# A change to a kernel

A Trainium2 kernel in raw Bass. Each change is traced through the code before it is run; then its result is given, and at the end why.

## The inputs

From the reference program:

~~~python
D_MODEL = 1024
BATCH = 1
SEQ = 256
DEPTH = 1
HEAD_DIM = 64
N_HEADS = D_MODEL // HEAD_DIM
MOBA_HEADS = N_HEADS // 2
DIL_HEADS = N_HEADS - MOBA_HEADS
MOBA_WIDTH = MOBA_HEADS * HEAD_DIM
DIL_WIDTH = DIL_HEADS * HEAD_DIM
MIX_WIDTH = MOBA_WIDTH + DIL_WIDTH
IN_WIDTH = 3 * MIX_WIDTH
MOBA_BLOCK = 256
MOBA_TOPK = 3
MOBA_Q_CHUNK = 32
DIL_PAIRS = ((128, 1), (512, 4), (2048, 16))
DIL_BLOCK = 128
REL_BUCKETS = 32
REL_MAX_EXACT = 16
REL_MAX_DIST = 2048
PEER_HEADS = 8
PEER_N_KEYS = 128
PEER_N_EXPERTS = PEER_N_KEYS * PEER_N_KEYS
PEER_TOPK = 16
PEER_DK = 128
PEER_CHUNK = 128
DEEPNORM_ALPHA = (2 * DEPTH) ** 0.25
DEEPNORM_BETA = (8 * DEPTH) ** -0.25
LN_EPS = 1e-5
NEG_INF = -1e30
kernel_name = "hybrid_moba_dilated_peer_block"
_drawn_inputs = setup_inputs
def setup_inputs(seed: int = 0) -> dict:
    key = jax.random.key(seed)
    ks = jax.random.split(key, 17)
    f32 = jnp.float32
    def nrm(k, shape, s):
        return jax.random.normal(k, shape, f32) * s
    beta = DEEPNORM_BETA
    col_scale = jnp.concatenate([
        jnp.ones((2 * MOBA_WIDTH,), f32), jnp.full((MOBA_WIDTH,), beta, f32),
        jnp.ones((2 * DIL_WIDTH,), f32), jnp.full((DIL_WIDTH,), beta, f32)])
    return {
        "x": nrm(ks[0], (BATCH, SEQ, D_MODEL), 1.0),
        "c": nrm(ks[1], (BATCH, D_MODEL), 1.0),
        "w_ada": nrm(ks[2], (DEPTH, D_MODEL, 6 * D_MODEL), 0.2 * D_MODEL ** -0.5),
        "b_ada": nrm(ks[3], (DEPTH, 6 * D_MODEL), 0.01),
        "w_in": nrm(ks[4], (DEPTH, D_MODEL, IN_WIDTH), D_MODEL ** -0.5) * col_scale,
        "rel_bias": nrm(ks[5], (N_HEADS, REL_BUCKETS), 0.2),
        "gn_moba": 1.0 + nrm(ks[6], (DEPTH, MOBA_WIDTH), 0.02),
        "gn_dil": 1.0 + nrm(ks[7], (DEPTH, DIL_WIDTH), 0.02),
        "w_out": nrm(ks[8], (DEPTH, MIX_WIDTH, D_MODEL), beta * MIX_WIDTH ** -0.5),
        "ln1_g": 1.0 + nrm(ks[9], (DEPTH, D_MODEL), 0.02),
        "ln1_b": nrm(ks[10], (DEPTH, D_MODEL), 0.02),
        "w_q_peer": nrm(ks[11], (DEPTH, D_MODEL, PEER_HEADS * PEER_DK), D_MODEL ** -0.5),
        "sub_keys": nrm(ks[12], (DEPTH, 2, PEER_N_KEYS, PEER_DK // 2), (PEER_DK // 2) ** -0.5),
        "peer_u": nrm(ks[13], (DEPTH, PEER_N_EXPERTS, D_MODEL), beta * D_MODEL ** -0.5),
        "peer_v": nrm(ks[14], (DEPTH, PEER_N_EXPERTS, D_MODEL), beta),
        "ln2_g": 1.0 + nrm(ks[15], (DEPTH, D_MODEL), 0.02),
        "ln2_b": nrm(ks[16], (DEPTH, D_MODEL), 0.02),
    }
def setup_inputs(seed=0):
    import zlib
    import numpy as np
    out = dict(_drawn_inputs(seed))
    spreads = {}
    factors = {'gn_moba': 11.416, 'gn_dil': 12.071, 'ln2_g': 8.351, 'ln2_b': 8.225}
    for name, (base, spread) in spreads.items():
        noise = np.random.default_rng([zlib.crc32(name.encode()), seed]).standard_normal(out[name].shape)
        drawn = base * np.exp(spread * noise) if base else spread * noise
        out[name] = __import__('jax').numpy.asarray(drawn.astype(out[name].dtype))
    for name, factor in factors.items():
        out[name] = (out[name] * factor).astype(out[name].dtype)
    return out
~~~

## The kernel

This version passes the check below. Parts that the changes do not touch are left out, as marked.

~~~python
import math
from contextlib import ExitStack
import numpy as np
import concourse.bass as bass
from concourse import mybir
F32 = mybir.dt.float32
I32 = mybir.dt.int32
U32 = mybir.dt.uint32
ALU = mybir.AluOpType
ACT = mybir.ActivationFunctionType
AX = mybir.AxisListType
P = 128
D = 1024
T = 256
NT = T // P
KC = D // P
HD = 64
NH = 16
CH = 512
BUCKETS = 32
ROW = 384
MASKED = -1e30
ALPHA = 2.0 ** 0.25
EPS = 1e-5
SCALE = HD ** -0.5
PH = 8
NK = 128
TOPK = 16
SLOTS = PH * TOPK
PAIR = 2 * TOPK
TURNS = SLOTS // PAIR
RING = 8
WRING = 4
TAKEN = -3e38
DIAGS = 4
PIECES = 12
EXP_PIECE = 7
STREAM = [("ada", 0), ("ada", 2), ("in", 0), ("ada", 1), ("ada", 3), ("in", 1), ("ada", 4), ("ada", 5), ("ada", 6), ("in", 2),
          ("in", 3), ("in", 4), ("ada", 7), ("ada", 8), ("in", 5), ("ada", 9), ("ada", 10), ("out", 1), ("out", 0), ("q", 0),
          ("ada", 11), ("q", 1)]
LN_PLACE, MOD_PLACE = 4, 5
W_PLACES = [0, 1, LN_PLACE, 2, 3, MOD_PLACE, 3, 1, 2, 0, 3, LN_PLACE, 1, 2, 1, 3, 2, LN_PLACE, 2, 3, 1]
W_ROUND = [W_PLACES[:n].count(place) for n, place in enumerate(W_PLACES)]
W_ORDER = [0, 2, 1, 3, 4, 5, 6, 7, 8, 9, 10, 11]
NARROW = [6, 7, 0, 1, 2, 3]
WIDE = [4, 5] + NARROW
WIDE_FROM = 36
G1, SH2, SC2, G2 = range(4)
UNITS = [(0, 0, 0, 0), (0, 0, 1, 0), (0, 1, 0, 0), (0, 1, 1, 0), (1, 1, 0, 0), (1, 1, 0, 1), (1, 1, 1, 0), (1, 1, 1, 1),
         (1, 0, 0, 0), (1, 0, 0, 1), (1, 0, 1, 0), (1, 0, 1, 1)]
FIRST = (0, 1)
PLAN = (
    [("wsum", 0), ("bias",), ("modp", 0), ("qkz", 0, 0), ("qkz", 0, 1), ("qkz", 1, 0), ("qkz", 1, 1), ("wsum", 2), ("modc", 0), ("qkh", 0, 0), ("qkh", 0, 1), ("wsum", 1), ("modp", 1),
     ("qkh", 1, 0), ("wsum", 3), ("modc", 1), ("qkh", 1, 1), ("qk", 0, 0), ("qk", 0, 1), ("qk", 1, 0), ("qk", 1, 1), ("wsum", 4)]
    + [("tflip", j) for j in range(8)]
    + [("wsum", 5), ("wsum", 6), ("S", 0), ("S", 1), ("v", 0, 0), ("Tr", 0), ("Tr", 1), ("wsum", 7), ("qk", 2, 0), ("PV", 0), ("PV", 1),
       ("modrow", 0), ("madd", 0), ("modrow", 1), ("madd", 1), ("qk", 2, 1), ("yT", 0, 0), ("modrow", 2), ("wsum", 8), ("madd", 2),
       ("qk", 3, 0), ("modrow", 3), ("madd", 3), ("qk", 3, 1), ("wsum", 9), ("S", 2), ("S", 3), ("modrow", 4), ("madd", 4),
       ("v", 1, 0), ("wsum", 10), ("Tr", 2), ("Tr", 3), ("modrow", 5), ("wo", 0, 0, 1), ("madd", 5), ("PV", 2), ("PV", 3), ("ny", 0),
       ("wo", 0, 0, 0), ("yT", 0, 1), ("xa", 0), ("modrow", 6), ("wo", 0, 1, 1), ("wo", 0, 1, 0), ("rows2",), ("madd", 6), ("ln1a", 0),
       ("v", 1, 1), ("ln1b", 0), ("hT", 0, 0), ("hT", 0, 1), ("S", 4), ("S", 5), ("q", 0, 0), ("Tr", 4),
       ("s", 0, 0, 0), ("s", 0, 0, 1), ("Tr", 5), ("q", 0, 1), ("s", 0, 1, 0), ("s", 0, 1, 1), ("PV", 4), ("PV", 5), ("v", 0, 1)]
)
PLAN = PLAN[:-3] + [("piece", 0, j) for j in range(PIECES)] + [("free", 1)] + PLAN[-3:] + [("free", 2), ("wsum", 11), ("modrow", 7), ("madd", 7), ("free", 3)]
HEAD1 = [(0,), (1, 2), (3,), (4, 5), (6,), (7,), (8,), (9, 10), (11,)]
BESIDE = {
    1: [("S", 6), ("S", 7)], 3: [("Tr", 6), ("Tr", 7)], 5: [("PV", 6), ("PV", 7)], 7: [("yT", 1, 1)],
    8: [("S", 8), ("S", 9)], 10: [("Tr", 8), ("Tr", 9)], 12: [("PV", 8), ("PV", 9)],
    15: [("S", 10), ("S", 11)], 17: [("Tr", 10), ("Tr", 11)], 19: [("PV", 10), ("PV", 11)], 20: [("ny", 1)], 21: [("yT", 1, 0)],
    22: [("wo", 1, 1, 1)], 24: [("wo", 1, 1, 0)], 25: [("xa", 1)], 26: [("wo", 1, 0, 1)], 28: [("wo", 1, 0, 0)], 29: [("free", 4), ("ln1a", 1)],
    31: [("ln1b", 1)], 32: [("q", 0, 2)], 34: [("s", 0, 2, 0)], 35: [("s", 0, 2, 1)], 37: [("hT", 1, 0)], 38: [("hT", 1, 1)],
    44: [("q", 0, 3)], 46: [("s", 0, 3, 0)], 47: [("s", 0, 3, 1)], 48: [("x1", 0)], 52: [("q", 1, 2)], 56: [("x1", 1)],
    60: [("q", 1, 3)], 68: [("q", 1, 0)], 76: [("q", 1, 1)],
} | {84 + 2 * i + z: [("s", 1, i, z)] for i in range(4) for z in range(2)}
def gather_steps(i):
    turn, s = divmod(i, TOPK)
    out = [("dot", i)]
    if i < len(HEAD1):
        out += [("piece", 1, j) for j in HEAD1[i]]
    head, j = divmod(i - TOPK // 2, TOPK)
    if head >= 0 and head + 2 < NT * PH and j < PIECES:
        out += [("piece", head + 2, j)]
    out += BESIDE.get(i, [])
    if i >= SLOTS:
        out += {SLOTS + 3: [("ln2a", 0)], SLOTS + 7: [("ln2b", 0)], SLOTS + 10: [("ln2c", 0, n) for n in range(2)]}.get(i, [])
    return out + [("slot", i)]
PLAN += [step for i in range(NT * SLOTS) for step in gather_steps(i)]
PLAN += [("ln2a", 1), ("ln2b", 1), ("ln2c", 1, 0), ("ln2c", 1, 1)]
CHUNK = {key: n for n, key in enumerate(STREAM)}
STEP_BANKS = 6
NO_FILL = ("qkz", "qkh", "modp", "ny", "xa", "rows2", "ln1a", "ln1b", "x1", "piece", "madd", "wsum", "free", "dot", "slot", "ln2a", "ln2b", "ln2c")
FILLS = [s for s in PLAN if s[0] not in NO_FILL]
LATE = [("wo", 0, 1, n) for n in range(2)]
PLACE = {s: (n % STEP_BANKS, n // STEP_BANKS) for n, s in enumerate(s for s in FILLS if s not in LATE)}
PLACE |= {s: (STEP_BANKS + n % 2, n // 2) for n, s in enumerate(LATE)}
RING_AT = [(NARROW[i % len(NARROW)] if i < WIDE_FROM else WIDE[(i - WIDE_FROM) % RING]) for i in range(NT * SLOTS)]
RING_ROUND = [RING_AT[:i].count(r) for i, r in enumerate(RING_AT)]
RING_BEFORE = [max((j for j in range(i) if RING_AT[j] == r), default=None) for i, r in enumerate(RING_AT)]
def unit_heads(u):
    t, g, par, half = UNITS[u]
    b0, n = (0, 4) if t == 0 else (2 * half, 2)
    return b0, n, 8 * g + 4 * par + b0
class Steps:
    def __init__(self, eng, sem):
        self.eng, self.sem, self.n = eng, sem, 0
    def then(self, ins):
        ins.then_inc(self.sem, 1)
        self.n = self.n + 1
    def settle(self):
        self.eng.wait_ge(self.sem, self.n)
def build(nc, A, out):
    ctx = ExitStack()
    with ctx:
        def sb(name, shape, dt=F32):
            return ctx.enter_context(nc.sbuf_tensor(name, shape, dt))
        def sem(name):
            return ctx.enter_context(nc.semaphore(name))
        ring = sb("ring", [P, RING, 2 * D])
        wring = ring[:].rearrange("p r c -> p (r c)").rearrange("p (w k n) -> p w k n", w=WRING, k=KC)
        xT_y = sb("xT_y", [P, KC * T])
        xT = xT_y[:].rearrange("p (k t) -> p k t", k=KC)
        y = xT_y[:].rearrange("p (t c) -> p t c", t=NT)
        hT_yT = sb("hT_yT", [P, KC * T])
        hT = hT_yT[:].rearrange("p (k t) -> p k t", k=KC)
        x = sb("x", [P, NT, D])
        QT_h2T = sb("QT_h2T", [P, KC * T])
        QT = QT_h2T[:].rearrange("p (b t) -> p b t", b=KC)
        h2T = [part.rearrange("p (k c) -> p k c", k=KC) for part in (xT_y[:, 0:D], QT_h2T[:, D:2 * D])]
        KT_qT = sb("KT_qT", [P, KC * T])
        KT = KT_qT[:].rearrange("p (b t) -> p b t", b=KC)
        qT = KT_qT[:].rearrange("p (t h c) -> p t h c", t=NT, h=PH)
        V_x1 = sb("V_x1", [P, NT, D])
        H_s = sb("H_s", [P, NH * T])
        hankel = H_s[:].rearrange("p (h k) -> p h k", h=NH)
        yT = [part.rearrange("p (k c) -> p k c", k=KC) for part in (H_s[:, D:2 * D], hT_yT[:, 0:D])]
        scores = H_s[:].rearrange("p (t h z n) -> p t h z n", t=NT, h=PH, z=2)
        T_h2 = sb("T_h2", [P, NH * T])
        toep = T_h2[:].rearrange("p (h k) -> p h k", h=NH)
# ... lines 139 to 143 left out
        places = [wring[:, n] for n in range(WRING)] + [tile[:].rearrange("p r (k n) -> p (r k) n", n=CH) for tile in (lnw, mod)]
        ln1 = H_s[:, NT * D:].rearrange("p (r c) -> p r c", r=2)
        halves = {"high": (T_h2[:, NT * D:], H_s[:, NT * D:])}
        acc = sb("acc", [P, 4, CH])
        probs = sb("probs", [P, 4 * CH])
# ... lines 149 to 162 left out
        badac = sb("badac", [P, 2 * KC])
        modc = sb("modc", [P, 2 * KC])
        gn = sb("gn", [P, KC])
        skT = sb("skT", [P, NK])
        epsc = sb("epsc", [P, 1])
# ... lines 168 to 193 left out
        bank = [ctx.enter_context(nc.psum_tensor(f"bank{i}", [P, CH], F32))[:] for i in range(8)]
# ... lines 195 to 197 left out
        c_in, badac_in, bias_in, xT_in, consts_in, x_in, rows_in, ln1_in, gnsk_in = (sem(n) for n in (
            "c_in", "badac_in", "bias_in", "xT_in", "consts_in", "x_in", "rows_in", "ln1_in", "gnsk_in"))
# ... lines 200 to 211 left out
        slot_in = [sem(f"slot_in{i}") for i in range(RING)]
        ring_free, slot_done = sem("ring_free"), sem("slot_done")
        dots_ready, diag_ready = sem("dots_ready"), sem("diag_ready")
        f_taken, out_ready, out_done = sem("f_taken"), sem("out_ready"), sem("out_done")
        def tile_sum(t):
            return (bank[STEP_BANKS:], bank[:2])[t]
        def filled(eng, step):
            b, n = PLACE[step]
            eng.wait_ge(bank_full[b], n + 1)
            return bank[b]
        def freed(step):
            return bank_free[PLACE[step][0]]
        def settle_bank(eng, step):
            b, n = PLACE[step]
            eng.wait_ge(bank_free[b], n + 1)
        def arrived(eng, n, z):
            eng.wait_ge(w_in[W_PLACES[n]][z], 16 * (W_ROUND[n] + 1))
        def chunk(eng, key):
            n = CHUNK[key]
            arrived(eng, n, 0)
            arrived(eng, n, 1)
            return places[W_PLACES[n]]
        def query_weights(eng, t, i):
            if t == 0 and i < 2:
                return lambda k, w=chunk(eng, ("q", 0)): w[:, k, :]
            part = "low" if i < 2 else "high"
            eng.wait_ge(wq_in[part], 32)
            w = [half.rearrange("p (k n) -> p k n", n=CH) for half in halves[part]]
            return lambda k: w[k // (KC // 2)][:, k % (KC // 2), :]
        def query_T(t, i):
            return qT_first[i] if t == 0 and i < 2 else qT[:, t, 2 * i:2 * i + 2]
        def summed(eng, c):
            eng.wait_ge(acc_ready, W_ORDER.index(c) + 1)
        block = ctx.enter_context(nc.Block())
        @block.sync
        def _(sp):
            sp.dma_start(cin[:], A["c"]).then_inc(c_in, 16)
            def load(key, halves=(0, 1)):
                n = CHUNK[key]
                src = A["w"][n].rearrange("p (k n) -> p k n", k=KC)
                for z in halves:
                    half = slice(KC // 2 * z, KC // 2 * (z + 1))
                    sp.dma_start(places[W_PLACES[n]][:, half], src[:, half]).then_inc(w_in[W_PLACES[n]][z], 16)
            load(("ada", 0))
            load(("ada", 2))
            sp.dma_start(xT, A["xT"].rearrange("p (k t) -> p k t", k=KC)).then_inc(xT_in, 16)
            load(("in", 0), (0,))
            load(("ada", 1))
            load(("ada", 3))
            load(("in", 1), (0,))
            load(("in", 0), (1,))
            load(("in", 1), (1,))
            summed(sp, 2)
            summed(sp, 3)
            load(("ada", 4))
            load(("ada", 5))
            load(("ada", 6))
            load(("in", 2))
            summed(sp, 4)
            load(("in", 3))
            filled(sp, ("qk", 0, 1))
            load(("in", 4))
            summed(sp, 5)
            load(("ada", 7))
            filled(sp, ("qk", 1, 1))
            sp.dma_start(mod[:].rearrange("p r c -> p (r c)"), A["b_ada_r"].broadcast_to([P, 4 * D])).then_inc(rows_in, 16)
            summed(sp, 6)
            load(("ada", 8))
            summed(sp, 7)
            load(("in", 5))
            sp.dma_start(x[:], A["x"].rearrange("(t p) c -> p t c", p=P)).then_inc(x_in, 16)
            sp.dma_start(gn[:], A["gn"]).then_inc(gnsk_in, 16)
            sp.dma_start(skT[:], A["skT"]).then_inc(gnsk_in, 16)
            filled(sp, ("qk", 2, 1))
            load(("ada", 9))
            filled(sp, ("tflip", 7))
            sp.dma_start(ln1.rearrange("p r c -> p (r c)"), A["ln"][:, 0:2 * D].broadcast_to([P, 2 * D])).then_inc(ln1_in, 16)
            summed(sp, 8)
            load(("ada", 10))
            filled(sp, ("qk", 3, 1))
            load(("out", 1))
            summed(sp, 10)
            load(("out", 0))
            load(("q", 0))
            filled(sp, ("v", 1, 1))
            load(("ada", 11))
            def load_half(part, z):
                n = CHUNK[("q", 1 if part == "high" else 0)]
                sp.dma_start(halves[part][z], A["w"][n, :, 2 * D * z:2 * D * z + 2 * D]).then_inc(wq_in[part], 16)
            sp.wait_ge(rows2_ready, 1)
            load_half("high", 1)
            settle_bank(sp, ("S", 7))
            load_half("high", 0)
            filled(sp, ("PV", len(UNITS) - 1))
            load_half("low", 0)
            for g in range(2):
                filled(sp, ("wo", 1, g, 1))
            sp.dma_start(lnw[:].rearrange("p r c -> p (r c)"), A["ln"].broadcast_to([P, 4 * D])).then_inc(lnw_in, 16)
            filled(sp, ("yT", 1, 0))
            filled(sp, ("yT", 1, 1))
            sp.wait_ge(sq_ready, 2)
            filled(sp, ("q", 0, 3))
            load_half("low", 1)
            for t in range(NT):
                for n in range(2):
                    half = slice(CH * n, CH * n + CH)
                    sp.wait_ge(out_ready, 2 * t + n + 1)
                    sp.dma_start(out[0, P * t:P * t + P, half], V_x1[:, t, half]).then_inc(out_done, 16)
            sp.wait_ge(out_done, 16 * 2 * NT)
        @block.tensor
        def _(pe):
            def open_bank(step):
                b, n = PLACE[step]
                if n:
                    pe.wait_ge(bank_free[b], n)
                return bank[b], bank_full[b]
            def product(dst, lhs, rhs, n=KC):
                for k in range(n):
                    last = nc.tensor.matmul(dst, lhs(k), rhs(k), start=(k == 0), stop=(k == n - 1))
                return last
            def slot(i):
                t, s = divmod(i, SLOTS)
                pe.wait_ge(diag_ready, i + 1)
                for n in range(2):
                    last = nc.tensor.matmul(tile_sum(t)[n], diag[:, i % DIAGS, :],
                                            ring[:, RING_AT[i], D + CH * n:D + CH * n + CH],
                                            start=(s == 0), stop=(s == SLOTS - 1))
                last.then_inc(slot_done, 1)
            def column_sums(dst, c):
                summed(pe, c)
                for j in range(4):
                    last = nc.tensor.matmul(dst[:, 4 * c + j:4 * c + j + 1], acc[:, c, P * j:P * j + P], ones[:, 0:1], start=True, stop=True)
                return last
            def projection(dst, c, i, parts):
                n = CHUNK[("in", (0, 1, 3, 4)[c])]
                w = places[W_PLACES[n]]
                for j in range(2):
                    for k in range(KC // 2 * parts[0], KC // 2 * (parts[-1] + 1)):
                        if i == 0 and j == 0 and k % (KC // 2) == 0:
                            arrived(pe, n, 2 * k // KC)
                        if c == 0 and i == 0 and j == 0:
                            pe.wait_ge(hT_ready, k + 1)
                        last = nc.tensor.matmul(dst[:, T * j:T * j + T], w[:, k, P * (2 * i + j):P * (2 * i + j) + P],
                                                hT[:, k, :], start=(k == 0 and c >= 2), stop=(k == KC - 1 and (j == 1 or c >= 2)))
                return last
            for step in PLAN:
                kind = step[0]
                if kind == "slot":
                    i = step[1]
                    if i == 0:
                        for late in LATE:
                            settle_bank(pe, late)
                    if i == SLOTS:
                        for b in range(2):
                            pe.wait_ge(bank_free[b], sum(1 for place in PLACE.values() if place[0] == b))
                    slot(i)
                if kind == "modp":
                    pe.wait_ge(set_ready, 1)
                    column_sums(open_bank(("modc", step[1]))[0], step[1])
                if kind == "qkz":
                    pe.wait_ge(set_ready, 1)
                    nc.tensor.matmul(open_bank(("qk",) + step[1:])[0], nought[:, 0:P], nought, start=True, stop=False)
                if kind == "qkh":
                    projection(bank[PLACE[("qk",) + step[1:]][0]], *step[1:], (0,))
                if kind in NO_FILL:
# ... lines 377 to 383 left out
                elif kind == "qk":
                    c, i = step[1:]
                    projection(dst, c, i, (1,) if c < 2 else (0, 1)).then_inc(full, 1)
                elif kind == "v":
                    g, t = step[1:]
                    w = chunk(pe, ("in", 2 + 3 * g))
                    product(dst[:], lambda k: hT[:, k, P * t:P * t + P], lambda k: w[:, k, :]).then_inc(full, 1)
                elif kind == "tflip":
                    pe.wait_ge(consts_in, 16)
# ... lines 393 to 398 left out
                elif kind == "S":
                    t, g, par, half = UNITS[step[1]]
                    b0, n, _ = unit_heads(step[1])
                    for i in range(2):
                        settle_bank(pe, ("qk", 2 * g, i))
                        settle_bank(pe, ("qk", 2 * g + 1, i))
                    r = slice(HD * par, HD * par + HD)
                    keys = P * (t + 1)
# ... lines 407 to 409 left out
                    last.then_inc(full, 1)
                elif kind == "Tr":
                    pe.wait_ge(exp_ready, step[1] + 1)
                    pe.wait_ge(consts_in, 16)
                    for j in range(4):
                        last = nc.tensor.transpose(dst[:, P * j:P * j + P], prob[:, step[1] % 2, P * j:P * j + P], ident)
                    last.then_inc(full, 1)
                elif kind == "PV":
                    t, g, par, half = UNITS[step[1]]
                    b0, n, _ = unit_heads(step[1])
                    settle_bank(pe, ("Tr", step[1]))
                    for tt in range(t + 1):
                        settle_bank(pe, ("v", g, tt))
# ... lines 423 to 428 left out
                    last.then_inc(full, 1)
                elif kind == "yT":
                    t, g = step[1:]
                    for u, unit in enumerate(UNITS):
                        if unit[:2] == (t, g):
                            settle_bank(pe, ("PV", u))
                    for j in range(4):
                        last = nc.tensor.transpose(dst[:, P * j:P * j + P], y[:, t, P * (4 * g + j):P * (4 * g + j) + P], ident)
                    last.then_inc(full, 1)
                elif kind == "wo":
                    t, g, n = step[1:]
                    w = chunk(pe, ("out", n))
                    settle_bank(pe, ("yT", t, g))
                    product(dst[:], lambda k: yT[t][:, KC // 2 * g + k, :], lambda k: w[:, KC // 2 * g + k, :], KC // 2).then_inc(full, 1)
                elif kind == "hT":
                    t, i = step[1:]
                    pe.wait_ge(h2_ready, t + 1)
                    for j in range(4):
                        last = nc.tensor.transpose(dst[:, P * j:P * j + P], h2[t][:, P * (4 * i + j):P * (4 * i + j) + P], ident)
                    last.then_inc(full, 1)
                elif kind == "q":
                    t, i = step[1:]
                    w = query_weights(pe, t, i)
                    settle_bank(pe, ("hT", t, 0))
                    settle_bank(pe, ("hT", t, 1))
                    for j in range(2):
                        c = P * (2 * (i % 2) + j)
                        last = product(dst[:, P * j:P * j + P], lambda k: w(k)[:, c:c + P], lambda k: h2T[t][:, k, :])
                    last.then_inc(full, 1)
                elif kind == "s":
                    t, i, z = step[1:]
                    pe.wait_ge(gnsk_in, 32)
                    settle_bank(pe, ("q", t, i))
                    r = slice(HD * z, HD * z + HD)
                    for j in range(2):
                        last = nc.tensor.matmul(dst[:, P * j:P * j + P], query_T(t, i)[r, j, :], skT[r, :], start=True, stop=True)
                    last.then_inc(full, 1)
        @block.scalar
        def _(act):
            own = Steps(act, act_step)
            nc.scalar.dma_start(badac[:], A["b_ada_c"]).then_inc(badac_in, 16)
            for name, dst in (("relT", relT[:]), ("onehot", onehot), ("maskrow", maskrow)):
                nc.scalar.dma_start(dst, A[name]).then_inc(bias_in, 16)
            nc.scalar.dma_start(consts[:], A["consts"]).then_inc(consts_in, 16)
            act.wait_ge(set_ready, 1)
            act.wait_ge(c_in, 16)
            nc.scalar.activation(ctanh[:], cin[:], ACT.Tanh, scale=0.5).then_inc(tanh_ready, 1)
            settle_bank(act, ("bias",))
            nc.scalar.dma_start(A["scratch"], biasrow).then_inc(biasrow_out, 16)
            act.wait_ge(biasrow_out, 16)
            shifts = bass.AP(A["scratch"].tensor, 0, [[1, P], [ROW, NH], [1, T]])
            nc.scalar.dma_start(hankel, shifts).then_inc(hankel_in, 16)
            def route_exp(head):
                act.wait_ge(best_ready, head + 1)
                nc.scalar.activation(bexp[:], bdiff[:], ACT.Exp, accum_out=bsum[:, 0:1]).then_inc(bexp_ready, 1)
            def weigh(i):
                r = i % PAIR
                act.wait_ge(dots_ready, i + 1)
                own.then(nc.scalar.activation(gel[:, r:r + 1], pre[:, r:r + 1], ACT.Gelu))
                if i % TOPK == 0:
                    act.wait_ge(g_ready, i // TOPK + 1)
                own.settle()
                own.then(nc.scalar.mul(weight[:, r:r + 1], gel[:, r:r + 1], g_all[:, i:i + 1]))
                own.settle()
                if i >= DIAGS:
                    act.wait_ge(slot_done, i - DIAGS + 1)
                nc.scalar.mul(diag[:, i % DIAGS, :], ident, weight[:, r:r + 1]).then_inc(diag_ready, 1)
            def load_sqrt():
                own.settle()
                own.then(nc.scalar.activation(spare[:], epsc[:], ACT.Sqrt))
            def evacuate(step, dst, src):
                nc.scalar.copy(dst, src).then_inc(freed(step), 1)
            def deviation(i, z):
                load_sqrt()
                act.wait_ge(mean_ready, i + 1)
                own.settle()
                own.then(nc.scalar.activation(junk[:], z, ACT.Square, bias=lnst[:, i, 2:3], accum_out=lnst[:, i, 3:4]))
                own.settle()
                nc.scalar.activation(lnst[:, i, 4:5], lnst[:, i, 3:4], ACT.Sqrt, bias=epsc[:], scale=1.0 / D).then_inc(std_ready, 1)
            for step in PLAN:
                kind = step[0]
                if kind == "tflip":
                    src = filled(act, step)
                    evacuate(step, T_h2[:, CH * step[1]:CH * step[1] + CH], src[:])
                elif kind == "qk":
                    c, i = step[1:]
                    dst = (QT, KT)[c % 2][:, 4 * (c // 2) + 2 * i:4 * (c // 2) + 2 * i + 2, :]
                    evacuate(step, dst, filled(act, step)[:].rearrange("p (j t) -> p j t", j=2))
                elif kind == "v":
                    g, t = step[1:]
                    evacuate(step, V_x1[:, t, CH * g:CH * g + CH], filled(act, step)[:])
                elif kind == "S":
                    t = UNITS[step[1]][0]
                    _, n, _ = unit_heads(step[1])
                    keys = P * (t + 1)
                    act.wait_ge(negmax_ready, step[1] + 1)
                    for j in range(n):
                        part = prob[:, step[1] % 2, keys * j:keys * j + keys]
                        last = nc.scalar.activation(part, part, ACT.Exp, bias=negmax[:, step[1], j:j + 1],
                                                    accum_out=psum_p[:, step[1], j:j + 1])
                    last.then_inc(exp_ready, 1)
                elif kind == "Tr":
                    if step[1] >= 2:
                        b, n = PLACE[("PV", step[1] - 2)]
                        act.wait_ge(bank_full[b], n + 1)
                    evacuate(step, probT[:, step[1] % 2, :], filled(act, step)[:])
                elif kind == "ny":
                    t = step[1]
                    load_sqrt()
                    for u, unit in enumerate(UNITS):
                        if unit[0] == t:
                            settle_bank(act, ("PV", u))
                    for g in range(2):
                        own.then(nc.scalar.activation(junk[:, 0:CH], y[:, t, CH * g:CH * g + CH], ACT.Square,
                                                      accum_out=ystat[:, t, 0, g:g + 1]))
                        own.settle()
                    nc.scalar.activation(ystat[:, t, 1, :], ystat[:, t, 0, :], ACT.Sqrt, bias=epsc[:],
                                         scale=1.0 / CH).then_inc(sq_ready, 1)
                elif kind == "ln1a":
                    t = step[1]
                    deviation(t, x[:, t, :])
                elif kind == "hT":
                    t, i = step[1:]
                    evacuate(step, h2T[t][:, 4 * i:4 * i + 4, :], filled(act, step)[:].rearrange("p (j c) -> p j c", j=4))
                elif kind == "q":
                    t, i = step[1:]
                    evacuate(step, query_T(t, i), filled(act, step)[:, 0:2 * P].rearrange("p (j c) -> p j c", j=2))
                elif kind == "s":
                    t, i, z = step[1:]
                    evacuate(step, scores[:, t, 2 * i:2 * i + 2, z, :], filled(act, step)[:, 0:2 * P].rearrange("p (j n) -> p j n", j=2))
                elif kind == "piece" and step[2] == EXP_PIECE:
                    route_exp(step[1])
                elif kind == "free":
                    if step[1] == 1:
                        filled(act, ("q", 0, 1))
                        act.sem_inc(ring_free, 2)
                    elif step[1] == 2:
                        filled(act, ("v", 0, 1))
                        act.sem_inc(ring_free, 2)
                    elif step[1] == 3:
                        summed(act, 11)
                        act.sem_inc(ring_free, 2)
                    else:
                        for g in range(2):
                            filled(act, ("wo", 1, g, 0))
                        act.sem_inc(ring_free, 2)
                elif kind == "dot":
                    weigh(step[1])
                elif kind == "ln2a":
                    deviation(NT + step[1], V_x1[:, step[1], :])
        @block.vector
        def _(dve):
            own = Steps(dve, dve_step)
            nc.vector.memset(ones[:], 1.0)
            nc.vector.memset(nought, 0.0)
            nc.vector.memset(epsc[:], EPS).then_inc(set_ready, 1)
            dve.wait_ge(tanh_ready, 1)
            own.then(nc.vector.tensor_scalar(ctanh[:], ctanh[:], 1.0, 0.5, ALU.add, ALU.mult))
            own.settle()
            nc.vector.tensor_tensor(cact[:], ctanh[:], cin[:], ALU.mult).then_inc(cact_ready, 1)
            def add_residual(i, gate, f, res, z):
                halves = [slice(CH * n, CH * n + CH) for n in range(2)]
                own.settle()
                for n in range(2):
                    src, ready, taken = f[n]
                    dve.wait_ge(*ready)
                    nc.vector.tensor_tensor(acc[:, n, :], src, gate[:, halves[n]], ALU.mult).then_inc(taken[0], 1)
                for n in range(2):
                    dve.wait_ge(*f[n][2])
                    own.then(nc.vector.scalar_tensor_tensor(z[:, halves[n]], res[:, halves[n]], ALPHA,
                                                            acc[:, n, :], ALU.mult, ALU.add, accum_out=lnst[:, i, n:n + 1]))
# ... lines 600 to 602 left out
            def gate(t, g):
                for n in range(2):
                    half = slice(CH * n, CH * n + CH)
                    src = filled(dve, ("wo", t, g, n))
                    nc.vector.scalar_tensor_tensor(acc[:, n, :], src, ystat[:, t, 2, g:g + 1], mod[:, G1, half],
                                                   ALU.mult, ALU.mult).then_inc(freed(("wo", t, g, n)), 1)
            def centre(i, z, gain, dst):
                dve.wait_ge(mean_ready, i + 1)
                own.then(nc.vector.scalar_tensor_tensor(dst, z, lnst[:, i, 2:3], gain, ALU.add, ALU.mult))
            def inverse(i):
                dve.wait_ge(std_ready, i + 1)
                nc.vector.reciprocal(lnst[:, i, 5:6], lnst[:, i, 4:5]).then_inc(inverse_ready, 1)
            def scale(i, centred, offset, dst):
                own.settle()
                dve.wait_ge(inverse_ready, i + 1)
                return nc.vector.scalar_tensor_tensor(dst, centred, lnst[:, i, 5:6], offset, ALU.mult, ALU.add)
            def dot(i):
                r = RING_AT[i]
                dve.wait_ge(slot_in[r], 16 * (RING_ROUND[i] + 1))
                nc.vector.tensor_tensor_reduce(ring[:, r, 0:D], ring[:, r, 0:D], h2[i // SLOTS], 1.0, 0.0,
                                               ALU.mult, ALU.add, pre[:, i % PAIR:i % PAIR + 1]).then_inc(dots_ready, 1)
            def route(head, piece):
                t, h = divmod(head, PH)
                both = scores[:, t, h]
# ... lines 627 to 629 left out
                own.settle()
                if piece == 0:
                    dve.wait_ge(consts_in, 16)
                    for z in range(2):
                        settle_bank(dve, ("s", t, h // 2, z))
                    for z in range(2):
                        own.then(nc.vector.max(v16[:, z, 0:8], both[:, z, :]))
                elif piece == 1:
                    for z in range(2):
                        own.then(nc.vector.match_replace(swork[:, z, :], v16[:, z, 0:8], both[:, z, :], TAKEN))
                    own.then(nc.vector.max_index(i16[:, 0, 0:8], v16[:, 0, 0:8], both[:, 0, :]))
                elif piece == 2:
                    for z in range(2):
                        own.then(nc.vector.max(v16[:, z, 8:16], swork[:, z, :]))
                    own.then(nc.vector.max_index(i16[:, 1, 0:8], v16[:, 1, 0:8], both[:, 1, :]))
                elif piece == 3:
                    own.then(nc.vector.tensor_tensor(cand[:, 0, :].rearrange("p (i j) -> p i j", i=TOPK),
                                                     v16[:, 0, :].unsqueeze(2).broadcast_to(square),
# ... lines 648 to 677 left out
            for step in PLAN:
# ... lines 679 to 714 left out
                elif kind == "madd":
# ... lines 716 to 719 left out
                    one = 0.0 if m // 2 == SH2 else 1.0
                    nc.vector.scalar_tensor_tensor(part, src[:], one, part, ALU.add, ALU.add).then_inc(freed(("modrow", m)), 1)
                elif kind == "S":
                    u = step[1]
# ... lines 724 to 750 left out
                elif kind == "xa":
                    t = step[1]
                    dve.wait_ge(x_in, 16)
                    dve.wait_ge(sq_ready, t + 1)
                    own.then(nc.vector.reciprocal(ystat[:, t, 2, :], ystat[:, t, 1, :]))
# ... lines 756 to 768 left out
                elif kind == "yT":
                    t, g = step[1:]
                    dve.wait_ge(gnsk_in, 32)
                    src = filled(dve, step)
                    nc.vector.tensor_tensor(yT[t][:, 4 * g:4 * g + 4, :], src[:].rearrange("p (j c) -> p j c", j=4),
# ... lines 774 to 812 left out
                elif kind == "ln2c":
                    t, n = step[1:]
                    half = slice(CH * n, CH * n + CH)
                    scale(NT + t, h2[t][:, half], lnw[:, 3, half], V_x1[:, t, half]).then_inc(out_ready, 1)
        @block.gpsimd
        def _(pool):
            for i in range(NT * SLOTS):
                r = RING_AT[i]
                if i % TOPK == 0:
                    pool.wait_ge(e_ready, i // TOPK + 1)
                if RING_BEFORE[i] is None:
                    pool.wait_ge(ring_free, 1 + sum(before is None for before in RING_BEFORE[:i]))
                else:
                    pool.wait_ge(slot_done, RING_BEFORE[i] + 1)
                nc.gpsimd.indirect_dma_start(ring[:, r, :], None, A["experts"],
                                             bass.IndirectOffsetOnAxis(ap=e_all[:, i:i + 1], axis=0)).then_inc(slot_in[r], 16)
def shape_constants():
    dist = (T - 1) - np.arange(ROW)
    n = np.maximum(dist, 1).astype(np.float32)
    large = BUCKETS // 2 + (np.log(n / 16) / math.log(2048 / 16) * 16).astype(np.int32)
    bucket = np.where(dist < 16, np.maximum(dist, 0), np.minimum(large, BUCKETS - 1))
    onehot = ((np.arange(BUCKETS)[:, None] == bucket) & (dist >= 0)).astype(np.float32)
    times = sum(((dist % d == 0) & (dist >= 0) & (dist <= w)).astype(np.int32) for w, d in ((128, 1), (512, 4), (2048, 16)))
    moba = np.where(dist >= 0, 0.0, MASKED)
    dil = np.where(times > 0, np.log(np.maximum(times, 1)), MASKED)
    maskrow = np.concatenate([np.tile(moba, (NH // 2, 1)), np.tile(dil, (NH // 2, 1))]).astype(np.float32)
    consts = np.concatenate([np.eye(P), np.eye(P)[::-1], np.tile(np.arange(TOPK), (P, 1))], 1).astype(np.float32)
    return onehot, maskrow, consts
def kernel(**inputs):
# ... lines 842 to 844 left out
    def columns(v):
        return v.reshape(-1, P).T
    def chunks(w):
        return w.reshape(KC, P, -1, CH).transpose(2, 1, 0, 3).reshape(-1, P, KC * CH)
# ... lines 849 to 866 left out
    feeds, A = {}, {}
    for name, v in arrays.items():
        v = np.ascontiguousarray(v)
        feeds[f"in_{name}"] = v
        A[name] = nc.dram_tensor(f"in_{name}", v.shape, mybir.dt.from_np(v.dtype), kind="ExternalInput").ap()
    A["scratch"] = nc.dram_tensor("scratch", (NH, ROW), F32, kind="Internal").ap()
    out = nc.dram_tensor("out_x", (1, T, D), F32, kind="ExternalOutput").ap()
# ... lines 874 to 877 left out
~~~

## The check

Each version is built for the chip and then run in the instruction-level simulator with its race detector on. The run must end, and the outputs must be finite and agree with the reference within bounds. A version can fail by a data race, a semaphore race, a deadlock, NaN or inf, wrong values, a read of memory that it has not written, or a refusal by the build. The simulator fills memory that was never written with NaN and refuses most reads of bytes that still belong to an earlier tile.

## Change 1, to the kernel above

~~~diff
--- before.py
+++ after.py
@@ -36,13 +36,13 @@
 PIECES = 12
 EXP_PIECE = 7
 STREAM = [("ada", 0), ("ada", 2), ("in", 0), ("ada", 1), ("ada", 3), ("in", 1), ("ada", 4), ("ada", 5), ("ada", 6), ("in", 2),
-          ("in", 3), ("in", 4), ("ada", 7), ("ada", 8), ("in", 5), ("ada", 9), ("ada", 10), ("out", 1), ("out", 0), ("q", 0),
-          ("ada", 11), ("q", 1)]
+          ("in", 3), ("in", 4), ("ada", 7), ("ada", 8), ("in", 5), ("ada", 9), ("ada", 10), ("out", 1), ("out", 0), ("ada", 11),
+          ("q", 0), ("q", 1)]
 LN_PLACE, MOD_PLACE = 4, 5
-W_PLACES = [0, 1, LN_PLACE, 2, 3, MOD_PLACE, 3, 1, 2, 0, 3, LN_PLACE, 1, 2, 1, 3, 2, LN_PLACE, 2, 3, 1]
+W_PLACES = [0, 1, LN_PLACE, 2, 3, MOD_PLACE, 3, 1, 2, 0, 3, LN_PLACE, 1, 2, 1, 3, 2, LN_PLACE, 2, 3, 3]
 W_ROUND = [W_PLACES[:n].count(place) for n, place in enumerate(W_PLACES)]
 W_ORDER = [0, 2, 1, 3, 4, 5, 6, 7, 8, 9, 10, 11]
-NARROW = [6, 7, 0, 1, 2, 3]
+NARROW = [2, 3, 6, 7, 0, 1]
 WIDE = [4, 5] + NARROW
 WIDE_FROM = 36
 G1, SH2, SC2, G2 = range(4)
@@ -50,22 +50,26 @@
          (1, 0, 0, 0), (1, 0, 0, 1), (1, 0, 1, 0), (1, 0, 1, 1)]
 FIRST = (0, 1)
 PLAN = (
-    [("wsum", 0), ("bias",), ("modp", 0), ("qkz", 0, 0), ("qkz", 0, 1), ("qkz", 1, 0), ("qkz", 1, 1), ("wsum", 2), ("modc", 0), ("qkh", 0, 0), ("qkh", 0, 1), ("wsum", 1), ("modp", 1),
-     ("qkh", 1, 0), ("wsum", 3), ("modc", 1), ("qkh", 1, 1), ("qk", 0, 0), ("qk", 0, 1), ("qk", 1, 0), ("qk", 1, 1), ("wsum", 4)]
+    [("qkz", c, i) for c in range(2) for i in range(2)]
+    + [("wsum", 0), ("bias",), ("modp", 0), ("wsum", 2), ("modc", 0), ("qkh", 0, 0), ("qkh", 0, 1), ("wsum", 1), ("modp", 1),
+       ("qkh", 1, 0), ("wsum", 3), ("modc", 1), ("qkh", 1, 1), ("qk", 0, 0), ("qk", 0, 1), ("qk", 1, 0), ("qk", 1, 1), ("wsum", 4)]
     + [("tflip", j) for j in range(8)]
     + [("wsum", 5), ("wsum", 6), ("S", 0), ("S", 1), ("v", 0, 0), ("Tr", 0), ("Tr", 1), ("wsum", 7), ("qk", 2, 0), ("PV", 0), ("PV", 1),
-       ("modrow", 0), ("madd", 0), ("modrow", 1), ("madd", 1), ("qk", 2, 1), ("yT", 0, 0), ("modrow", 2), ("wsum", 8), ("madd", 2),
-       ("qk", 3, 0), ("modrow", 3), ("madd", 3), ("qk", 3, 1), ("wsum", 9), ("S", 2), ("S", 3), ("modrow", 4), ("madd", 4),
-       ("v", 1, 0), ("wsum", 10), ("Tr", 2), ("Tr", 3), ("modrow", 5), ("wo", 0, 0, 1), ("madd", 5), ("PV", 2), ("PV", 3), ("ny", 0),
-       ("wo", 0, 0, 0), ("yT", 0, 1), ("xa", 0), ("modrow", 6), ("wo", 0, 1, 1), ("wo", 0, 1, 0), ("rows2",), ("madd", 6), ("ln1a", 0),
-       ("v", 1, 1), ("ln1b", 0), ("hT", 0, 0), ("hT", 0, 1), ("S", 4), ("S", 5), ("q", 0, 0), ("Tr", 4),
-       ("s", 0, 0, 0), ("s", 0, 0, 1), ("Tr", 5), ("q", 0, 1), ("s", 0, 1, 0), ("s", 0, 1, 1), ("PV", 4), ("PV", 5), ("v", 0, 1)]
+       ("modrow", 0), ("madd", 0), ("modrow", 1), ("madd", 1), ("qk", 2, 1), ("yT", 0, 0), ("modrow", 2), ("madd", 2), ("wsum", 8),
+       ("qk", 3, 0), ("modrow", 3), ("madd", 3), ("qk", 3, 1), ("wsum", 9), ("modrow", 4), ("madd", 4), ("wsum", 10), ("S", 2), ("S", 3),
+       ("v", 1, 0), ("modrow", 5), ("madd", 5), ("Tr", 2), ("Tr", 3), ("wsum", 11), ("wo", 0, 0, 1), ("PV", 2), ("PV", 3), ("ny", 0),
+       ("wo", 0, 0, 0), ("yT", 0, 1), ("modrow", 6), ("xa", 0), ("wo", 0, 1, 1), ("wo", 0, 1, 0), ("rows2",), ("madd", 6), ("ln1a", 0),
+       ("v", 1, 1), ("free", 0), ("modrow", 7), ("ln1b", 0), ("hT", 0, 0), ("hT", 0, 1), ("madd", 7), ("q", 0, 0),
+       ("s", 0, 0, 0), ("s", 0, 0, 1), ("q", 0, 1), ("s", 0, 1, 0), ("s", 0, 1, 1)]
+    + [("piece", 0, j) for j in range(PIECES)]
+    + [("free", 1), ("S", 4), ("S", 5), ("v", 0, 1), ("free", 2)]
 )
-PLAN = PLAN[:-3] + [("piece", 0, j) for j in range(PIECES)] + [("free", 1)] + PLAN[-3:] + [("free", 2), ("wsum", 11), ("modrow", 7), ("madd", 7), ("free", 3)]
 HEAD1 = [(0,), (1, 2), (3,), (4, 5), (6,), (7,), (8,), (9, 10), (11,)]
+LAG = 2
 BESIDE = {
-    1: [("S", 6), ("S", 7)], 3: [("Tr", 6), ("Tr", 7)], 5: [("PV", 6), ("PV", 7)], 7: [("yT", 1, 1)],
-    8: [("S", 8), ("S", 9)], 10: [("Tr", 8), ("Tr", 9)], 12: [("PV", 8), ("PV", 9)],
+    0: [("Tr", 4)], 1: [("Tr", 5)], 2: [("PV", 4), ("PV", 5)],
+    3: [("S", 6), ("S", 7)], 5: [("Tr", 6), ("Tr", 7)], 7: [("PV", 6), ("PV", 7)], 9: [("S", 8), ("S", 9), ("yT", 1, 1)],
+    11: [("Tr", 8), ("Tr", 9)], 13: [("PV", 8), ("PV", 9)],
     15: [("S", 10), ("S", 11)], 17: [("Tr", 10), ("Tr", 11)], 19: [("PV", 10), ("PV", 11)], 20: [("ny", 1)], 21: [("yT", 1, 0)],
     22: [("wo", 1, 1, 1)], 24: [("wo", 1, 1, 0)], 25: [("xa", 1)], 26: [("wo", 1, 0, 1)], 28: [("wo", 1, 0, 0)], 29: [("free", 4), ("ln1a", 1)],
     31: [("ln1b", 1)], 32: [("q", 0, 2)], 34: [("s", 0, 2, 0)], 35: [("s", 0, 2, 1)], 37: [("hT", 1, 0)], 38: [("hT", 1, 1)],
@@ -83,8 +87,9 @@
     out += BESIDE.get(i, [])
     if i >= SLOTS:
         out += {SLOTS + 3: [("ln2a", 0)], SLOTS + 7: [("ln2b", 0)], SLOTS + 10: [("ln2c", 0, n) for n in range(2)]}.get(i, [])
-    return out + [("slot", i)]
+    return out + ([("slot", i - LAG)] if i >= LAG else [])
 PLAN += [step for i in range(NT * SLOTS) for step in gather_steps(i)]
+PLAN += [("slot", NT * SLOTS - LAG + i) for i in range(LAG)]
 PLAN += [("ln2a", 1), ("ln2b", 1), ("ln2c", 1, 0), ("ln2c", 1, 1)]
 CHUNK = {key: n for n, key in enumerate(STREAM)}
 STEP_BANKS = 6
@@ -279,9 +284,6 @@
             load(("ada", 8))
             summed(sp, 7)
             load(("in", 5))
-            sp.dma_start(x[:], A["x"].rearrange("(t p) c -> p t c", p=P)).then_inc(x_in, 16)
-            sp.dma_start(gn[:], A["gn"]).then_inc(gnsk_in, 16)
-            sp.dma_start(skT[:], A["skT"]).then_inc(gnsk_in, 16)
             filled(sp, ("qk", 2, 1))
             load(("ada", 9))
             filled(sp, ("tflip", 7))
@@ -292,9 +294,11 @@
             load(("out", 1))
             summed(sp, 10)
             load(("out", 0))
+            sp.dma_start(x[:], A["x"].rearrange("(t p) c -> p t c", p=P)).then_inc(x_in, 16)
+            summed(sp, 9)
+            load(("ada", 11))
+            summed(sp, 11)
             load(("q", 0))
-            filled(sp, ("v", 1, 1))
-            load(("ada", 11))
             def load_half(part, z):
                 n = CHUNK[("q", 1 if part == "high" else 0)]
                 sp.dma_start(halves[part][z], A["w"][n, :, 2 * D * z:2 * D * z + 2 * D]).then_inc(wq_in[part], 16)
@@ -470,6 +474,8 @@
             for name, dst in (("relT", relT[:]), ("onehot", onehot), ("maskrow", maskrow)):
                 nc.scalar.dma_start(dst, A[name]).then_inc(bias_in, 16)
             nc.scalar.dma_start(consts[:], A["consts"]).then_inc(consts_in, 16)
+            nc.scalar.dma_start(gn[:], A["gn"]).then_inc(gnsk_in, 16)
+            nc.scalar.dma_start(skT[:], A["skT"]).then_inc(gnsk_in, 16)
             act.wait_ge(set_ready, 1)
             act.wait_ge(c_in, 16)
             nc.scalar.activation(ctanh[:], cin[:], ACT.Tanh, scale=0.5).then_inc(tanh_ready, 1)
@@ -559,14 +565,14 @@
                 elif kind == "piece" and step[2] == EXP_PIECE:
                     route_exp(step[1])
                 elif kind == "free":
-                    if step[1] == 1:
+                    if step[1] == 0:
+                        filled(act, ("v", 1, 1))
+                        act.sem_inc(ring_free, 2)
+                    elif step[1] == 1:
                         filled(act, ("q", 0, 1))
                         act.sem_inc(ring_free, 2)
                     elif step[1] == 2:
                         filled(act, ("v", 0, 1))
-                        act.sem_inc(ring_free, 2)
-                    elif step[1] == 3:
-                        summed(act, 11)
                         act.sem_inc(ring_free, 2)
                     else:
                         for g in range(2):
~~~

### Trace

1. The diff, hunk by hunk.
 - `STREAM`: ada 11 moves to index 19 and q 0 to index 20. `W_PLACES[20]` goes from 1 to 3. `NARROW` becomes [2, 3, 6, 7, 0, 1]. This touches the `ring` places, `w_in` counts and `RING_AT`.
 - `PLAN`: the four `qkz` move to the very front. wsum 8, 10 and 11, modrow, madd, S 2 to 5, Tr 4/5 and PV 4/5 move, a `("free", 0)` is added and `("free", 3)` goes. `PLACE` is derived from this order, so bank assignments change.
 - `LAG = 2`, and `BESIDE` entries 0 to 13 are rearranged.
 - `gather_steps`: `slot` is issued two steps late, and two trailing slots are appended.
 - sync: the x, gn and skT loads are removed from their place, and x is reloaded after out 0. ada 11 now waits for `summed(sp, 9)` and q 0 for `summed(sp, 11)`.
 - scalar: gn and skT are loaded there on `gnsk_in`.
 - scalar `free`: branch 0 waits for v(1,1), and branch 3 is removed.

2. Weight places. Wring place w covers ring slots 2w and 2w+1. Place 3 receives n = 4, 6, 10, 15, 19, 20, so ada 11 has `W_ROUND` 4 (target 80) and q 0 has 5 (target 96). Could ada 11 overwrite ada 9? `summed(sp, 9)` stands before `load(("ada", 11))`. Could q 0 overwrite ada 11? `summed(sp, 11)` stands before `load(("q", 0))`. Place 1 ends with in 5 (n = 14), read by v(1,0) and v(1,1). The write side is closed so far as `acc_ready` marks the end of each sum; the wsum code itself is left out.

3. Ring release. First uses are i = 0..5 on slots 2, 3, 6, 7, 0, 1, then i = 36 and 37 on slots 4 and 5. Their waits are `ring_free` 1 to 6, then 7 and 8. free 0 follows v(1,1), the last reader of place 1 (slots 2, 3). free 1 follows q(0,1), the last reader of q 0 in place 3 (slots 6, 7). free 2 follows v(0,1), the reader of in 2 in place 0 (slots 0, 1). free 4 follows wo(1,g,0), the reader of out 0 in place 2 (slots 4, 5). The four increments of 2 come in that order and make 8. Since i = 38 returns to slot 2 with `RING_BEFORE` 30, the later waits are on `slot_done` ≥ 31 and so on. No mismatch here.

4. PSUM places at the head of the plan. `FILLS` keeps the steps outside `NO_FILL` in PLAN order. `qkz`, `qkh`, `modp` and `wsum` are in `NO_FILL`, so the first fills are:
 - index 0: bias, bank 0, round 0
 - index 1: modc 0, bank 1, round 0
 - index 2: modc 1, bank 2, round 0
 - index 3: qk(0,0), bank 3, round 0
 - index 4: qk(0,1), bank 4, round 0
 - index 5: qk(1,0), bank 5, round 0
 - index 6: qk(1,1), 6 % 6 = bank 0, round 1

 That numbering is the same before the change, since the fill order up to here did not move. What moved is where `qkz` stands relative to bias.

5. What does TensorE do first? The new PLAN begins `[("qkz", c, i) for c in range(2) for i in range(2)]`, then wsum 0, then `("bias",)`. For each `qkz` the queue runs `pe.wait_ge(set_ready, 1)`, which the vector memset of `epsc` meets. It then calls `open_bank(("qk",) + step[1:])`:
 - qkz(0,0): bank 3, n = 0, no wait; the nought matmul is issued.
 - qkz(0,1): bank 4, n = 0, no wait.
 - qkz(1,0): bank 5, n = 0, no wait.
 - qkz(1,1): bank 0, n = 1, so `if n: pe.wait_ge(bank_free[b], n)` waits for `bank_free[0]` ≥ 1.

6. Can that wait be met by anyone before TensorE proceeds? `bank_free[0]` is incremented through `freed(step)` for steps placed on bank 0. The round-0 owner of bank 0 is bias; every other owner is qk(1,1) itself or later. The evacuation of bias likely follows its fill, and only TensorE can fill the PSUM bank through a matmul; the scalar queue's `settle_bank(act, ("bias",))` waits for exactly that `bank_free[0]` ≥ 1. The bias matmul stands behind qkz(1,1) in the same PE stream. The Trainium skill's architecture page gives each engine its own instruction stream and program counter, so a blocked wait at the head is not passed. Its TensorE page allows only LDWEIGHTS to be pulled ahead; matmuls start and complete in program order.

 In the earlier order bias came before the four `qkz`, so the wait followed the fill it depended on. Now it precedes it.

7. Could the evacuation of bias release the bank without a fill? The vector bias branch lies in the lines left out (679 to 714). An evacuation that did not wait for bias to be filled would read an unwritten bank, and nothing printed suggests it; the helper `filled` is what the printed evacuations use. The hidden PE lines 377 to 383 run under `if kind in NO_FILL` after the printed `qkz` branch, so they cannot retract a wait already issued. Are extra initial increments of `bank_free` possible? None is printed, and round 0 is deliberately exempted by `if n`, which fits a counter starting at zero.

8. The consequences spread: the scalar queue stops at `settle_bank(act, ("bias",))`, so the Hankel transfer never starts. wsum can proceed for a few chunks, but the column sums on TensorE never run and hT is never made. Sync stalls at `filled(sp, ("qk", 0, 1))` at the latest, since that bank is never marked full. GpSimd waits on `e_ready`. No engine can break the cycle.

9. The remaining places, briefly.
 - acc: wsum 11 is now early. If chunk c uses acc slot c % 4, its former reader is modrow 3, and madd 3 precedes on the vector queue; the wsum lines are left out.
 - Lag: at step i `weigh(i)` needs slot i-4 done, which TensorE issues at step i-2. Gather i needs slot i-6, issued at step i-4. Neither forms a cycle. Slot 128 lands at step 130, past the last bank 0/1 fill at step 91.
 - Attention: Tr 6 at step 5 follows PV 4 at step 2, S 8 at step 9 follows Tr 6, Tr 8 at step 11 follows PV 6 at step 7. In order.
 - gn and skT: two increments of 16 still reach the `gnsk_in` wait of 32, which is the full count.

10. Weighing. The one fault found is the circular wait on bank 0: qkz(1,1) waits for bias to be freed while standing before bias on TensorE. It involves no timing and is met on every schedule within the first few instructions. The expected result is a hang near the start, before any value could be compared.

Verdict before the run: it deadlocks (chance of passing: 3 in 100).

### Result

The version deadlocked.

~~~text
DeadlockException: Deadlock detected!
simulate(): machine quiescent with 14 timeline(s) still parked — deadlock:
  Core 0: PE waits for ACT, ACT waits for DVE, DVE waits for PE.
  Core 0: PE is stuck at I-147 (Matmult, kernel.py:377): bank_free0 (Sem108) is 0 and must be >= 1. ACT I-1851 (TensorCopy, kernel.py:506) would add 1, but comes 5 instructions after I-1841, where ACT is stuck; 17 more instructions would add to it.
  Core 0: ACT is stuck at I-1841 (DMACopy, kernel.py:483): bank_free0 (Sem108) is 0 and must be >= 1. DVE I-3946 (TensorTensor, kernel.py:689) would add 1, but DVE is stuck at it; 17 more instructions would add to it.
  Core 0: DVE is stuck at I-3946 (TensorTensor, kernel.py:689): bank_full0 (Sem100) is 0 and must be >= 1. PE I-149 (Matmult, kernel.py:385) would add 1, but comes 1 instruction after I-147, where PE is stuck; 17 more instructions would add to it.
  Core 0: PL is stuck at I-5683 (EventSemaphore, just before kernel.py:833): e_ready (Sem159) is 0 and must be >= 1. DVE I-4328 (TensorScalarPtr, kernel.py:678) would add 1, but comes 219 instructions after I-3946, where DVE is stuck; 15 more instructions would add to it.
  Core 0: SP is stuck at I-67 (EventSemaphore, just before kernel.py:259): acc_ready (Sem145) is 1 and must be >= 2. DVE I-3964 (TensorScalarPtr, kernel.py:717) would add 1, but comes 10 instructions after I-
~~~

## Trying a fix

Steps 5 and 6 found it. I-147 is the `qkz` for (1, 1), stuck on `bank_free0`; DVE's I-3946 awaits `bank_full0` from I-149, behind I-147. A repair must put this one `qkz` behind `("bias",)`; the other three own round 0 and stay first.

~~~diff
--- before.py
+++ after.py
@@ -51,6 +51,6 @@
 FIRST = (0, 1)
 PLAN = (
-    [("qkz", c, i) for c in range(2) for i in range(2)]
-    + [("wsum", 0), ("bias",), ("modp", 0), ("wsum", 2), ("modc", 0), ("qkh", 0, 0), ("qkh", 0, 1), ("wsum", 1), ("modp", 1),
+    [("qkz", 0, 0), ("qkz", 0, 1), ("qkz", 1, 0)]
+    + [("wsum", 0), ("bias",), ("modp", 0), ("qkz", 1, 1), ("wsum", 2), ("modc", 0), ("qkh", 0, 0), ("qkh", 0, 1), ("wsum", 1), ("modp", 1),
        ("qkh", 1, 0), ("wsum", 3), ("modc", 1), ("qkh", 1, 1), ("qk", 0, 0), ("qk", 0, 1), ("qk", 1, 0), ("qk", 1, 1), ("wsum", 4)]
     + [("tflip", j) for j in range(8)]
~~~

TensorE now fills bank 0 for `bias` before it waits for `bank_free[0]`, so the vector queue can free it. `qkz` is in `NO_FILL`, so no entry of `PLACE` moves, and (1, 1) still precedes its `qkh`. The printed ring releases, weight places and lagged slots count out. The remaining risk is a second fault among left-out lines, such as the tile behind `qT_first`, now written before S 4; it keeps the chance below certainty. Chance of passing: 82 in 100.

The patched version passed the check.

The run confirms the forecast; the patched version was not run on a chip. The patch cures the fault: the wait stays, now behind the fill it depends on. The cause's "must" is too strong: a `PLACE` that gave qk(1,1) a round 0 would also lift this wait. The fourth `qkz` loses its early place. Directly after `("bias",)`, before modp 0, is an alternative. `qT_first` was a guess at left-out lines.

## Why change 1 failed

The deciding rule comes from the code: a wait must not precede, on its own queue, the instruction on which its increment depends. The original passing kernel was protected by having bias ahead of all four `qkz`.

A chip would be expected to hang too (not run). The Trainium skill's architecture page gives each engine its own instruction stream, synchronised only by semaphores, and its TensorE page keeps matmuls in program order.

The trace in hindsight. The forecast of the trace was right, by the real cause. Steps 4 to 6 decided it.

Step 8 is false at "wsum can proceed for a few chunks": `acc_ready` stands at 1, so only wsum 0 finished, because DVE then blocks in bias. SP accordingly parks needing `acc_ready` ≥ 2, the value of `summed(sp, 2)`, before `filled(sp, ("qk", 0, 1))`. "hT is never made" there rested on left-out lines.

Step 7 rested on the left-out bias branch; the message settles it, since DVE's I-3946 waits for `bank_full0`. Step 7 is false, without effect on its conclusion, where it puts the hidden PE lines 377 to 383 under `if kind in NO_FILL`: `bias` is outside `NO_FILL`, and the message puts its fill, I-149, at kernel.py:385, which is line 381 of the kernel before the change. The guess about acc in step 9 rested on left-out wsum lines. Two details of step 9 are false, without effect on its conclusions. "Gather i needs slot i-6" holds only for i = 6 to 35; from i = 38 on it is slot i-8, issued at step i-6. The last bank 0/1 fill is s(1,3,0) at step 90, fill 103 on bank 1; step 91 fills bank 2. No second fault was named, and the patched version showed none.

To carry over. When steps that open or fill a PSUM bank are moved on a queue, recompute each one's bank and round, and check that the bank's owners of the earlier rounds are filled ahead of it on that same in-order queue, and that their release waits for nothing behind it.
